# A change to a kernel

A Trainium2 kernel in raw Bass. Each change is traced through the code before it is run; then its result is given, and at the end why.

## The inputs

From the reference program:

~~~python
D_MODEL = 2048
BATCH = 1
SEQ = 512
DEPTH = 1
DEC_BATCH = 1
DEC_SEQ = 32
PAST_LEN = 512
CHUNK = 64
CONV_DIM = D_MODEL // 2
CONV_WIDTH = 31
GLA_HEADS = 4
GLA_DK = D_MODEL // 16
GLA_DV = D_MODEL // 8
GLA_RANK = 16
GLA_TAU = 16.0
QK_DIM = GLA_HEADS * GLA_DK
V_DIM = GLA_HEADS * GLA_DV
IN_COLS = 2 * CONV_DIM + 2 * QK_DIM + 2 * V_DIM + GLA_RANK
PEER_HEADS = 8
PEER_NKEYS = 128
PEER_TOPK = 16
PEER_DKEY = 256
PEER_BLOCK = 128
N_EXPERTS = PEER_NKEYS * PEER_NKEYS
LN_EPS = 1e-5
ALPHA = (2.0 * DEPTH) ** 0.25
BETA = (8.0 * DEPTH) ** -0.25
kernel_name = 'hymba_conformer_gla_peer_stream'
_drawn_inputs = setup_inputs
def setup_inputs(seed: int = 0) -> dict:
    key = jax.random.key(seed)
    ks = jax.random.split(key, 24)
    nrm = lambda i, shape, s: jax.random.normal(ks[i], shape, jnp.float32) * s
    dsc = D_MODEL ** -0.5
    w_in = jnp.concatenate([
        nrm(0, (DEPTH, D_MODEL, CONV_DIM), dsc * BETA),
        nrm(1, (DEPTH, D_MODEL, CONV_DIM), dsc),
        nrm(2, (DEPTH, D_MODEL, 2 * QK_DIM), dsc),
        nrm(3, (DEPTH, D_MODEL, V_DIM), dsc * BETA),
        nrm(4, (DEPTH, D_MODEL, V_DIM + GLA_RANK), dsc),
    ], axis=-1)
    return {
        'x_prompt': nrm(5, (BATCH, SEQ, D_MODEL), 1.0),
        'x_sample': nrm(6, (DEC_BATCH, DEC_SEQ, D_MODEL), 1.0),
        'state_conv': nrm(7, (DEPTH, DEC_BATCH, CONV_WIDTH - 1, CONV_DIM), 0.5),
        'state_gla': nrm(8, (DEPTH, DEC_BATCH, GLA_HEADS, GLA_DK, GLA_DV), 0.5),
        'w_in': w_in,
        'conv_w': nrm(9, (DEPTH, CONV_WIDTH, CONV_DIM), CONV_WIDTH ** -0.5),
        'conv_b': nrm(10, (DEPTH, CONV_DIM), 0.02),
        'conv_ln_g': 1.0 + nrm(11, (DEPTH, CONV_DIM), 0.02),
        'conv_ln_b': nrm(12, (DEPTH, CONV_DIM), 0.02),
        'gla_gate_w': nrm(13, (DEPTH, GLA_RANK, QK_DIM), GLA_RANK ** -0.5),
        'gla_gate_b': 1.0 + nrm(14, (DEPTH, QK_DIM), 0.1),
        'gla_norm_g': 1.0 + nrm(15, (DEPTH, V_DIM), 0.02),
        'w_out': nrm(16, (DEPTH, D_MODEL, D_MODEL), dsc * BETA),
        'ln1_g': 1.0 + nrm(17, (DEPTH, D_MODEL), 0.02),
        'ln1_b': nrm(18, (DEPTH, D_MODEL), 0.02),
        'peer_w_query': nrm(19, (DEPTH, D_MODEL, PEER_HEADS * PEER_DKEY), dsc),
        'peer_sub_keys': nrm(20, (DEPTH, PEER_HEADS, 2, PEER_NKEYS, PEER_DKEY // 2), (PEER_DKEY // 2) ** -0.5),
        'peer_u': nrm(21, (DEPTH, N_EXPERTS, D_MODEL), dsc),
        'peer_v': nrm(22, (DEPTH, N_EXPERTS, D_MODEL), BETA),
        'ln2_g': 1.0 + nrm(23, (DEPTH, D_MODEL), 0.02),
        'ln2_b': jax.random.normal(jax.random.fold_in(key, 99), (DEPTH, D_MODEL), jnp.float32) * 0.02,
    }
def setup_inputs(seed=0):
    import zlib
    import numpy as np
    out = dict(_drawn_inputs(seed))
    spreads = {}
    factors = {'conv_ln_g': 3.089,
     'conv_ln_b': 3.152,
     'gla_norm_g': 3.164,
     'ln2_g': 2.882,
     'ln2_b': 2.846}
    for name, (base, spread) in spreads.items():
        noise = np.random.default_rng([zlib.crc32(name.encode()), seed]).standard_normal(out[name].shape)
        drawn = base * np.exp(spread * noise) if base else spread * noise
        out[name] = __import__('jax').numpy.asarray(drawn.astype(out[name].dtype))
    for name, factor in factors.items():
        out[name] = (out[name] * factor).astype(out[name].dtype)
    return out
~~~

## The kernel

This version passes the check below. Parts that the changes do not touch are left out, as marked.

~~~python
from contextlib import ExitStack
import numpy as np
import concourse.bass as bass
from concourse import mybir
from concourse.alu_op_type import AluOpType as ALU
F32 = mybir.dt.float32
F32R = mybir.dt.float32r
U32 = mybir.dt.uint32
I32 = mybir.dt.int32
ACT = mybir.ActivationFunctionType
AX = mybir.AxisListType.X
P = 128
TP, TS = 512, 32
T = TP + TS
TH = T // 2
D = 2048
KT = D // P
CONV, CW = 1024, 31
CT = CONV // P
NPAD = CW - 1
EXT = NPAD + TP + NPAD + TS
YL = EXT - NPAD
HEADS, DK, DV, RANK = 4, 128, 256, 16
TAU = 16.0
CH = 64
NC = TP // CH
PH, NKEY, TOPK = 8, 128, 16
TT = 5
EG = 8
NG = NKEY // EG
GC = 32
NGC = T // GC
EPS = 1e-5
ALPHA = 2.0 ** 0.25
AHEAD = 2
LEVELS = (32, 16, 8, 4, 2, 1)
class Counts:
    def __init__(self, eng):
        self.eng, self.base, self.loops = eng, {}, []
    def value(self, sem):
        v = self.base.get(sem.name, 0)
        for reg, per in self.loops:
            if per.get(sem.name, 0):
                v = reg * per[sem.name] + v
        return v
    def inc(self, ins, sem):
        ins.then_inc(sem, 1)
        self.base[sem.name] = self.base.get(sem.name, 0) + 1
    def done(self, ins, sem):
        self.inc(ins, sem)
        self.eng.wait_ge(sem, self.value(sem))
    def lag(self, ins, sem):
        self.inc(ins, sem)
        self.eng.wait_ge(sem, self.value(sem) - 1)
    def loop(self, n, per):
        return _Loop(self, n, per)
class _Loop:
    def __init__(self, c, n, per):
        self.c, self.n, self.per = c, n, {s.name: k for s, k in per.items()}
    def __enter__(self):
        self.fori = self.c.eng.Fori(0, self.n)
        reg = self.fori.__enter__()
        self.before = dict(self.c.base)
        self.c.loops.append((reg, self.per))
        return reg
    def __exit__(self, *e):
        self.c.loops.pop()
        if e[0] is None:
            for name in set(self.c.base) | set(self.per):
                got = self.c.base.get(name, 0) - self.before.get(name, 0)
                assert got == self.per.get(name, 0), (name, got, self.per.get(name, 0))
                self.c.base[name] = self.before.get(name, 0) + self.n * got
        return self.fori.__exit__(*e)
def program(nc, xT, w_in, w_f, w_out, w_q, u_t, v_t, conv_state, conv_w, conv_vec, gla_state,
# ... lines 75 to 77 left out
    with ctx:
        lo0 = -(-nc.sbuf_base // 32) * 32
        def at(name, shape, dt, off):
            return nc.alloc_sbuf_tensor_at(name, shape, dt, offset=lo0 + off)
        def sem(name):
            return ctx.enter_context(nc.semaphore(name))
        ROW = T * 4
        X0, X1 = 0, KT * ROW
        M0, M1 = 2 * KT * ROW, 3 * KT * ROW
        R0 = 4 * KT * ROW
        TILE = KT * P * 4
        C0 = R0 + 6 * TILE
# ... lines 90 to 92 left out
        r1 = at("r1", [P, KT, T], F32, X0)
        mh = at("mh", [P, KT, T], F32R, M0)
        ml = at("ml", [P, KT, T], F32R, M1)
        x_raw = at("x_raw", [P, KT, T], F32, M0)
        wraw = at("wraw", [P, 2, KT, P], F32, R0)
        wh = at("wh", [P, 2, KT, P], F32R, R0 + 2 * TILE)
# ... lines 99 to 105 left out
        lvec = at("lvec", [P, 4, KT], F32, C0 + 1696)
        wf_raw = at("wf_raw", [P, KT, RANK], F32, M1)
        z = at("z", [P, 6, T], F32, M0)
        bcum = at("bcum", [P, T], F32, M0 + 6 * ROW)
        keep = at("keep", [P, T], F32, M0 + 7 * ROW)
        state = at("state", [P, NC + 1, DV], F32, M1)
        kdN = at("kdN", [CH, NC + 1, P], F32, M1 + 9216)
        dist0 = at("dist0", [P, T], F32, M1 + 9216 + 4608)
        qe = [at(f"qe{u}", [P, T], F32, M0 + (14 + u) * ROW) for u in range(2)]
        ke = [at(f"ke{u}", [P, T], F32, M1 + (14 + u) * ROW) for u in range(2)]
        masks = at("masks", [CH, 7, CH], F32, S0)
        gw = at("gw", [RANK, HEADS, P], F32, S0 + 1792)
# ... lines 118 to 123 left out
        dist = [dist0, dist1]
        stmp = at("stmp", [CH, NC + 1, CH], F32, M1 + 9216)
        hf = at("hf", [P, CT, T], F32, M1 + CT * ROW)
        E0 = M0 + CT * ROW
        ext = at("ext", [P, 2, EXT], F32, E0)
        csum1 = at("csum1", [P, T], F32, E0 + 2 * EXT * 4)
        csum2 = at("csum2", [P, T], F32, E0 + 2 * EXT * 4 + ROW)
        E1 = E0 + 2 * EXT * 4 + 2 * ROW
        cst = at("cst", [P, CT, NPAD], F32, E1)
        cpo = at("cpo", [P, 2, CT, NPAD], F32, E1 + CT * NPAD * 4)
        assert E1 + 3 * CT * NPAD * 4 <= M0 + 14 * ROW
        yb = [at("yb0", [P, YL], F32, S0 + 6016), at("yb1", [P, YL], F32, S0 + 8320)]
        yfb = at("yfb", [P, 2, T], F32, S0 + 10624)
        csq = at("csq", [P, 2, T], F32, M1 + 14 * ROW)
        yf = at("yf", [P, CT, T], F32, M1)
        sum1 = at("sum1", [P, T], F32, S0 + 9344)
        sum2 = at("sum2", [P, T], F32, S0 + 11520)
        sq = at("sq", [P, T], F32, S0 + 13696)
        tmp = [at(f"tmp{u}", [P, T], F32, S0 + 15872 + u * ROW) for u in range(2)]
        x2t = [at(f"x2t{u}", [P, T], F32, S0 + u * ROW) for u in range(4)]
        SC = 4
        qT = at("qT", [P, 2, T], F32, M0)
        skT = at("skT", [P, 2 * PH, P], F32, M0 + 2 * ROW)
        o = M1
        sc = at("sc", [P, SC, TT, P], F32, o); o += SC * TT * P * 4
        scw = at("scw", [P, TT, P], F32, o); o += TT * P * 4
        cand = at("cand", [P, TT, 256], F32, o); o += TT * 1024
        candw = at("candw", [P, TT, 256], F32, o); o += TT * 1024
        oh = at("oh", [P, TT, 16, 16], F32, o); o += TT * 1024
        sv = at("sv", [P, 2, TT, 16], F32, o); o += 640
        si = at("si", [P, 2, TT, 16], U32, o); o += 640
        sif = at("sif", [P, 2, TT, 16], F32, o); o += 640
        bs = at("bs", [P, TT, 16], F32, o); o += 320
        pos = at("pos", [P, TT, 16], U32, o); o += 320
        pab = at("pab", [P, 2, TT, 16], U32, o); o += 640
        pabf = at("pabf", [P, 2, TT, 16], F32, o); o += 640
        assert o <= M1 + KT * ROW, o - M1
        picks = at("picks", [P, 3, TT, PH, 16], F32, S0)
        gsum = at("gsum", [P, TT * PH], F32, S0 + 7680)
        picksT = at("picksT", [P, 3, T], F32, S0 + 7840)
        gate_h = at("gate_h", [P, T], F32R, S0 + 14368)
        gate_l = at("gate_l", [P, T], F32R, S0 + 14368 + ROW)
        hb = at("hb", [P, 2, 2, T], F32, M0)
        gst = at("gst", [P, P, GC], F32, M0 + 4 * ROW)
        OH = 2 * 4 * P * 4
        oneAh = at("oneAh", [P, 2, 4, P], F32R, M1)
        oneAl = at("oneAl", [P, 2, 4, P], F32R, M1 + OH)
        oneB = at("oneB", [P, 2, 4, P], F32R, M1 + 2 * OH)
        Wh = [at(f"Wh{v}", [P, EG, T], F32R, X0 + v * KT * ROW) for v in range(2)]
        Wl = [at(f"Wl{v}", [P, EG, T], F32R, X0 + v * KT * ROW + EG * ROW) for v in range(2)]
        acc = at("acc", [P, KT, T], F32, M1)
        gt = at("gt", [P, NGC, EG, GC], F32, S0)
        hg = at("hg", [P, EG, T], F32, M0 + 4 * ROW)
        wt = [at(f"wt{v}", [P, T], F32, S0 + EG * ROW + v * ROW) for v in range(2)]
        fsum1 = at("fsum1", [P, T], F32, M0)
        fsum2 = at("fsum2", [P, T], F32, M0 + ROW)
        fsq = [at(f"fsq{u}", [P, T], F32, M0 + (2 + u) * ROW) for u in range(2)]
        ps = ctx.enter_context(nc.psum_tensor("ps", [P, 8, 512], F32))
        x_in = [sem(f"x_in{i}") for i in range(4)]
        consts_in, wf_in, keys_in = sem("consts_in"), sem("wf_in"), sem("sub_keys_in")
        w_in_s = [sem("w_slot0_in"), sem("w_slot1_in")]
        whi, wlo = sem("w_hi_split"), sem("w_lo_split")
        mm = sem("tile_mm_done")
        x_hi, x_lo = sem("x_hi_split"), sem("x_lo_split")
        f_mm, f_out, z_out, ones_set = sem("f_mm"), sem("f_out"), sem("z_out"), sem("ones_set")
        dve, act = sem("dve_step"), sem("act_step")
        gz_mm, soft, gz_ra, gz_rd = sem("gate_mm"), sem("softplus"), sem("gate_read_act"), sem("gate_read_dve")
        vt_mm, vt_out, kt_mm, kt_out = sem("v_turned"), sem("v_out"), sem("k_turned"), sem("k_out")
        dist_s, decay_s, qke, sc_mm, sc_out = (
            sem("distances"), sem("decays"), sem("qk_decayed"), sem("score_mm"), sem("score_out"))
        qb_s, kd_s, p_mm, p_out, o_mm, o_out, rs_mm, head_out = (
            sem("q_from_start"), sem("k_to_end"), sem("kv_mm"), sem("states"), sem("o_mm"), sem("o_out"),
            sem("rms_mm"), sem("head_done"))
        gs_in, st_out = sem("gla_state_in"), sem("gla_state_out")
        cst_in, cst_out = sem("conv_state_in"), sem("conv_state_out")
        sg_s, glu_s, yf_s, csq_s, yf_st, cst_s, cmean_mm, stat_s, ycn_s, ysilu_s, mixh_s, mix_s, mixc_s = (
            sem("gate_sigmoid"), sem("glu_done"), sem("conv_done"), sem("conv_square"), sem("conv_stored"),
            sem("conv_sums"), sem("conv_mean_mm"), sem("conv_stats_moved"), sem("conv_normed"),
            sem("conv_silu"), sem("mix_hi"), sem("head_mix_ready"),
            sem("conv_mix_ready"))
        yf_in = [sem("conv_back0"), sem("conv_back1")]
        r_s, rsq_s, rsq_u, rst_s, rmean_mm, x2n_s, x2a_s, x2h_s, x2_s, sc_set = (
            sem("residual_ready"), sem("residual_square"), sem("residual_square_used"), sem("norm1_sums"),
            sem("norm1_mean_mm"), sem("x2_normed"), sem("x2_scaled"), sem("x2_hi"), sem("x2_ready"),
            sem("score_pad_set"))
        inv_s, root_s = sem("inverse_variance"), sem("inverse_deviation")
        q_out, s_mm, s_out, topk_s, gd_s, ge_s, picks_s, pt_mm, pt_out = (
            sem("q_out"), sem("key_scores"), sem("key_scores_out"), sem("head_picked"), sem("gate_diff"),
            sem("gate_exp"), sem("picks_ready"), sem("picks_turned"), sem("picks_turned_out"))
        oneh, g_mm, g_out = sem("one_hots"), sem("g_mm"), sem("g_out")
        g_st, h_st = sem("g_stored"), [sem("h_stored0"), sem("h_stored1")]
        g_in, h_in = sem("g_group_in"), sem("h_group_in")
        h_out, w_s, y_add, acc_set = sem("gelu_out"), sem("w_ready"), sem("y_added"), sem("acc_set")
        wp_s, wh_s = sem("w_product"), sem("w_hi")
        n2_sq, n2_used, n2_st, n2_mm, n2_dve, n2_pool, n2_out, y_st = (
            sem("norm2_square"), sem("norm2_square_used"), sem("norm2_sums"), sem("norm2_mean_mm"),
            sem("norm2_by_dve"), sem("norm2_by_pool"), sem("norm2_out"), sem("y_stored"))
        POOL_K = range(2, KT, 3)
        NZ, NCV, NO, NQ = 6 * HEADS, 2 * CT, KT, 2 * PH
        A_OUT, A_Q, A_U = NZ + NCV, NZ + NCV + NO, NZ + NCV + NO + NQ
        BLK = 10
        assert BLK * HEADS == A_OUT and 2 * HEADS == CT
        A_V = A_U + NKEY
        U_A, U_B = 4, NGC
        U_C = NKEY // 4 - U_A - U_B
        halves = [slice(h * TH, (h + 1) * TH) for h in range(2)]
        e_state, e_sample = NPAD + TP, NPAD + TP + NPAD
        def n_conv(c):
            return BLK * (c // 2) + 2 * (c % 2)
        def n_head(h, j):
            return BLK * h + 4 + j
        chunks = [(c, c * CH, CH) for c in range(NC)] + [(NC, TP, TS)]
        def parts(a):
            return a.rearrange("p (h t) -> p h t", h=2)
        def zr(u):
            return ps[:, 2 * u:2 * u + 2, 0:TH]
        def yr(u):
            return ps[:, 4 + 2 * u:6 + 2 * u, 0:TH]
        def f(ap):
            return ap.bitcast(F32)
        block = ctx.enter_context(nc.Block())
        @block.sync
        def _(sp):
            def load(dst, src, s):
                sp.dma_start(dst, src).then_inc(s, 16)
            def tile(src, u):
                load(wraw[:, u], src, w_in_s[u])
            def pairs(w):
                return w.rearrange("(n u) p k c -> n u p k c", u=2)
# ... lines 253 to 261 left out
            def stream(src, n0, i0, i1):
                s = pairs(src)
                with sp.Fori(0, i1 - i0) as i:
                    for u in range(2):
                        sp.wait_ge(wlo, i * 2 + (n0 + u - 1))
                        tile(s[bass.ds(i + i0, 1), u].rearrange("o p k c -> (o p) k c"), u)
            stream(w_in, 2, 1, (NZ + NCV) // 2)
            stream(w_out, A_OUT, 0, NO // 2)
            s = pairs(w_q)
            for u in range(2):
                sp.wait_ge(wlo, A_Q + u - 1)
                tile(s[0, u], u)
            sp.wait_ge(mm, A_Q)
            load(skT[:], sub_keys, keys_in)
            stream(w_q, A_Q + 2, 1, NQ // 2)
            stream(u_t, A_U, 0, NKEY // 2)
            gsrc = g_dram.rearrange("c j (g e) t -> g j c (e t)", e=EG)
            hsrc = h_dram.rearrange("(g n) p u t -> g p n (u t)", n=EG // 2)
            vs = v_t.rearrange("(g n u) p k c -> g n u p k c", u=2, n=EG // 2)
            def group_in(g):
                for dst, src, q in ((gt[:].rearrange("p c e t -> p c (e t)"), gsrc, g_in),
                                    (hg[:].rearrange("p (n u) t -> p n (u t)", u=2), hsrc, h_in)):
                    a = src[g] if isinstance(g, int) else src[bass.ds(g, 1)].rearrange("o p n q -> (o p) n q")
                    load(dst, a, q)
            def v_pairs(g, i0, i1):
                with sp.Fori(i0, i1) as i:
                    for u in range(2):
                        sp.wait_ge(wlo, (g * EG + (A_V - 1 + u)) + i * 2)
                        t = vs[bass.ds(g, 1), bass.ds(i, 1), u]
                        tile(t.rearrange("o q p k c -> (o q p) k c"), u)
            sp.wait_ge(g_st, 16 * NGC)
            for v in range(2):
                sp.wait_ge(h_st[v], 16 * (EG // 4))
            group_in(0)
            with sp.Fori(0, NG - 1) as g:
                v_pairs(g, 0, EG // 4)
                sp.wait_ge(w_s, g * EG + EG)
                for v in range(2):
                    sp.wait_ge(h_st[v], 16 * (NKEY // 4))
                group_in(g + 1)
                v_pairs(g, EG // 4, EG // 2)
            with sp.Fori(NG - 1, NG) as g:
                v_pairs(g, 0, EG // 2)
            for k in range(0, KT, 2):
                sp.wait_ge(n2_out, k + 2)
                sp.dma_start(y_out[:, k:k + 2], acc[:, k:k + 2]).then_inc(y_st, 16)
            sp.wait_ge(y_st, 16 * (KT // 2))
        @block.gpsimd
        def _(pool):
            nc.gpsimd.memset(ones[:], 1.0).then_inc(ones_set, 1)
            def lo(n, u, freed):
                pool.wait_ge(whi, n + 1)
                if freed is not None:
                    pool.wait_ge(mm, freed)
                nc.gpsimd.tensor_tensor(wl[:, u], wraw[:, u], f(wh[:, u]), ALU.subtract).then_inc(wlo, 1)
            for u in range(2):
                lo(u, u, None)
            def lo_pairs(i0, i1):
                with pool.Fori(i0, i1) as i:
                    for u in range(2):
                        lo(i * 2 + u, u, i * 2 + (u - 1))
# ... lines 323 to 330 left out
            lo_pairs(A_Q // 2 + 1, A_V // 2 + 1)
            with pool.Fori(1, NKEY // 2) as i:
                for u in range(2):
                    lo(i * 2 + (A_V + u), u, i * 4 + (A_V + 2 * u - 2))
# ... lines 335 to 340 left out
        def _(pe):
            mat = nc.tensor.matmul
            def job(u, n, ah, al, out, waits, first_k=None, ks=range(KT), begin=True, end=True):
                if begin:
                    pe.wait_ge(wlo, n + 1)
                    for s, v in waits:
                        pe.wait_ge(s, v)
                for k in ks:
                    if first_k:
                        first_k(k)
                    for w, m in ((wh, ah), (wh, al), (wl, ah)):
                        for h in range(2):
                            ins = mat(out[:, h], w[:, u, k], m[:, k, halves[h]],
                                      start=(begin and k == ks[0] and w is wh and m is ah),
                                      stop=(end and k == ks[-1] and w is wl))
                if end:
                    ins.then_inc(mm, 1)
            pe.sem_inc(g_mm, AHEAD)
            pe.wait_ge(wf_in, 16)
            for k in range(KT):
# ... lines 361 to 366 left out
            def mean_mm(s1, s2, b, wait, value, done):
                pe.wait_ge(wait, value)
                for j, s in enumerate((s1, s2)):
                    for i in range(2):
                        ins = mat(ps[:, b + 2 * j + i, 0:TH], ones[:], s[:, halves[i]], start=True, stop=True)
                ins.then_inc(done, 1)
            def conv_waits(c, gate):
                if c % 2:
                    return [(sg_s if gate else glu_s, c)]
                return [(z_out, 3 * c if gate else 3 * c - 1)] if c else []
            def conv_piece(h, i):
                if h + 1 == HEADS:
                    return
                c, gate, q = 2 * h + 2 + i // 8, i // 4 % 2, i % 4
                job(gate, n_conv(c) + gate, xh, xl, zr(gate), conv_waits(c, gate),
                    ks=range(4 * q, 4 * q + 4), begin=(q == 0), end=(q == 3))
            def gla(h):
# ... lines 384 to 386 left out
                for i in range(2):
                    ins = mat(ps[:, 4 + i, 0:TH], gw[:, h], flr[:, halves[i]], start=True, stop=True)
                ins.then_inc(gz_mm, 1)
                if h == HEADS - 1:
# ... lines 391 to 442 left out
                pe.wait_ge(p_out, 2 * h + 1)
                mat(ps[:, 4, 0:DV], kdN[0:TS, NC], vN[0:TS, NC], start=True, stop=True).then_inc(p_mm, 1)
                conv_piece(h, 12)
                pe.wait_ge(qb_s, h + 1)
# ... lines 447 to 473 left out
            def w_out_k(k):
                if k >= CT:
                    pe.wait_ge(mix_s, 1 + (k >= 12))
                else:
                    pe.wait_ge(mixc_s, k + 1)
            for u in range(2):
                job(u, A_OUT + u, mh, ml, zr(u), [(stat_s, 1)], w_out_k, ks=range(CT, KT), end=False)
            for k in range(CT):
                for u in range(2):
                    job(u, A_OUT + u, mh, ml, zr(u), [], w_out_k, ks=range(k, k + 1), begin=False, end=(k == CT - 1))
            with pe.Fori(1, NO // 2) as i:
                for u in range(2):
                    job(u, i * 2 + (A_OUT + u), mh, ml, zr(u), [(r_s, i * 2 + (u - 1))])
            mean_mm(sum1, sum2, 4, rst_s, 1, rmean_mm)
            def x2_k(k):
                pe.wait_ge(x2_s, k + 1)
            def q_job(u, n):
                job(u, n + A_Q, xh, xl, zr(u), [(q_out, n - 1)])
            def key_scores(u, n):
                pe.wait_ge(q_out, n + 1)
                if not (isinstance(n, int) and n < 2):
                    pe.wait_ge(s_out, n - 1)
                for tt in range(TT):
                    m = P if tt < 4 else TS
                    o_ps = ps[0:m, 4 + 2 * u, tt * P:tt * P + P] if tt < 4 else ps[0:m, 5 + 2 * u, 0:P]
                    key = skT[:, n] if isinstance(n, int) else skT[:, bass.ds(n, 1)].rearrange("p o c -> p (o c)")
                    ins = mat(o_ps, qT[:, u, tt * P:tt * P + m], key, start=True, stop=True)
                ins.then_inc(s_mm, 1)
            for k in range(KT):
# ... lines 503 to 506 left out
            key_scores(0, 0)
            with pe.Fori(1, NQ // 2) as i:
                q_job(0, i * 2)
                key_scores(1, i * 2 - 1)
# ... lines 511 to 513 left out
            def u_tile(n, u):
                job(u, n + A_U, xh, xl, zr(u), [(h_out, n + 1)])
            def g_group(q, v, bank):
                pe.wait_ge(oneh, q + 1)
                pe.wait_ge(g_out, q + 1)
                for t in range(4):
                    o_ps = ps[:, bank, t * P:(t + 1) * P]
                    mat(o_ps, oneB[:, v, t], oneAh[:, v, t], start=True, stop=False)
                    ins = mat(o_ps, oneB[:, v, t], oneAl[:, v, t], start=False, stop=True)
                ins.then_inc(g_mm, 1)
            pe.wait_ge(q_out, NQ)
            with pe.Fori(0, U_A) as i:
                for w in range(4):
                    u_tile(i * 4 + w, w % 2)
# ... lines 528 to 537 left out
            pe.wait_ge(pt_out, 1)
            with pe.Fori(0, U_B) as i:
                for w in range(4):
                    u_tile(i * 4 + (4 * U_A + w), w % 2)
                    for q in range(2):
                        g_group(i * 8 + (2 * w + q), q, 4 + (2 * w + q) % 4)
            with pe.Fori(0, U_C) as i:
                for w in range(4):
                    u_tile(i * 4 + (4 * (U_A + U_B) + w), w % 2)
            def v_products(v, u, d, e):
                for w, m in ((wh, Wh[v]), (wh, Wl[v]), (wl, Wh[v])):
                    for h in range(2):
                        ins = mat(yr(d)[:, h], w[:, u, d * EG + e], m[:, e, halves[h]],
                                  start=(e == 0 and w is wh and m is Wh[v]), stop=(e == EG - 1 and w is wl))
                return ins
            def v_tile(g, v, i, u):
                pe.wait_ge(wlo, (g * EG + (A_V + u + 1)) + i * 2)
                pe.wait_ge(w_s, g * EG + EG)
                for d in range(2):
                    pe.wait_ge(y_add, g * KT + (i * 4 + (2 * u + d + 1)))
                    for e in range(EG):
                        ins = v_products(v, u, d, e)
                    ins.then_inc(mm, 1)
            def v_group(g, v, i0=0):
                with pe.Fori(i0, EG // 2) as i:
                    for u in range(2):
                        v_tile(g, v, i, u)
# ... lines 565 to 570 left out
                    ins = v_products(0, 0, d, e)
                    if e == EG - 1:
                        ins.then_inc(mm, 1)
            v_tile(0, 0, 0, 1)
            v_group(0, 0, 1)
            v_group(1, 1)
            with pe.Fori(1, NG // 2) as g:
                for v in range(2):
                    v_group(g * 2 + v, v)
            mean_mm(fsum1, fsum2, 4, n2_st, 1, n2_mm)
        @block.scalar
        def _(a):
            C = Counts(a)
            go = nc.scalar.activation
            def hi(n, u, freed):
                a.wait_ge(w_in_s[u], n * 8 + (16 - 8 * u))
                if freed is not None:
                    a.wait_ge(mm, freed)
                go(wh[:, u], wraw[:, u], ACT.Copy).then_inc(whi, 1)
            a.sem_inc(g_out, 4)
            a.sem_inc(h_out, AHEAD)
            for i in range(4):
                a.wait_ge(x_in[i], 16)
                go(xh[:, 4 * i:4 * i + 4], x_raw[:, 4 * i:4 * i + 4], ACT.Copy).then_inc(x_hi, 1)
            hi(0, 0, None)
            hi(1, 1, None)
            a.wait_ge(f_mm, 1)
            go(parts(flr[:]), ps[0:RANK, 4:6, 0:TH], ACT.Copy).then_inc(f_out, 1)
            a.wait_ge(consts_in, 16 * 9)
            def root(buf, n):
                a.wait_ge(inv_s, n + 1)
                go(buf[:], buf[:], ACT.Sqrt).then_inc(root_s, 1)
            def gla_state_in(h):
                a.dma_start(state[:, 0], gla_state[:, h]).then_inc(gs_in, 16)
            gla_state_in(0)
            a.wait_ge(x_lo, 4)
            a.dma_start(cst[:], conv_state).then_inc(cst_in, 16)
            def conv_value(c):
                n = n_conv(c)
                a.wait_ge(mm, n + 1)
                hi(n + 2, 0, None)
            def conv_gate(c):
                n, e = n_conv(c) + 1, c % 2
                a.wait_ge(mm, n + 1)
                if c >= 2:
                    a.wait_ge(yf_s, c - 1)
                go(ext[:, e, NPAD:NPAD + TH], ps[:, 2, 0:TH], ACT.Sigmoid)
                go(ext[:, e, NPAD + TH:e_state], ps[:, 3, 0:TP - TH], ACT.Sigmoid)
                go(ext[:, e, e_sample:EXT], ps[:, 3, TP - TH:TH], ACT.Sigmoid).then_inc(sg_s, 1)
                hi(n + 2, 1, None)
            def conv_square(c):
                a.wait_ge(yf_s, c + 1)
                a.dma_start(yf_dram[c], yfb[:, c % 2]).then_inc(yf_st, 16)
                go(csq[:, c % 2], yfb[:, c % 2], ACT.Square).then_inc(csq_s, 1)
# ... lines 625 to 627 left out
            def gla(h):
                nxt = 2 * h + 2 if h + 1 < HEADS else None
                a.wait_ge(gz_mm, h + 1)
                C.done(go(parts(qe[0][:]), yr(0), ACT.Abs, bias=gb[:, h:h + 1]), gz_ra)
# ... lines 632 to 669 left out
                ins.then_inc(o_out, 1)
                if not nxt:
                    a.wait_ge(st_out, 32 * HEADS)
                    for i in range(2):
# ... lines 674 to 699 left out
            for c in range(CT + 1):
# ... lines 701 to 704 left out
                if c:
                    a.wait_ge(ysilu_s, c)
                    go(mh[:, c - 1], yf[:, c - 1], ACT.Copy).then_inc(mixh_s, 1)
            with C.loop(NO // 2, {}) as i:
                for u in range(2):
                    n = i * 2 + u
                    a.wait_ge(mm, n + (A_OUT + 1))
                    hi(n + (A_OUT + 2), u, None)
                    a.wait_ge(r_s, n + 1)
                    a.wait_ge(rsq_u, n + 1)
# ... lines 715 to 725 left out
            def q_evict(u, n, hi_next):
                a.wait_ge(mm, n + (A_Q + 1))
                if not (isinstance(n, int) and n < 2):
                    a.wait_ge(s_mm, n - 1)
                go(parts(qT[:, u]), zr(u), ACT.Copy).then_inc(q_out, 1)
                if hi_next:
                    hi(n + (A_Q + 2), u, None)
            def score_evict(n, slot, first=False):
                a.wait_ge(s_mm, n + 1)
                if not first:
                    a.wait_ge(topk_s, n - (SC - 1))
                go(sc[:, slot, 0:4].rearrange("p q k -> p (q k)"), ps[:, 4 + 2 * (slot % 2), :], ACT.Copy)
                go(sc[0:TS, slot, 4], ps[0:TS, 5 + 2 * (slot % 2), 0:P], ACT.Copy).then_inc(s_out, 1)
            for n in range(SC):
                q_evict(n % 2, n, True)
                if n:
                    score_evict(n - 1, n - 1, True)
            with a.Fori(1, NQ // SC) as i:
                for j in range(SC):
                    q_evict(j % 2, i * SC + j, True)
                    score_evict(i * SC + (j - 1), (j - 1) % SC)
            score_evict(NQ - 1, SC - 1)
            def u_tile(n, w, first):
                a.wait_ge(mm, n + (A_U + 1))
                if w % 2 == 0 and not first:
                    a.wait_ge(h_st[w // 2], (n - w) * 4)
                C.done(go(parts(hb[:, w // 2, w % 2]), zr(w % 2), ACT.Gelu), h_out)
                hi(n + (A_U + 2), w % 2, None)
            def h_store(i, w):
                d = h_dram[bass.ds(i * 2 + w // 2, 1)] if not isinstance(i, int) else h_dram[2 * i + w // 2:2 * i + w // 2 + 1]
                a.dma_start(d.rearrange("o p u t -> (o p) u t"), hb[:, w // 2]).then_inc(h_st[w // 2], 16)
            def u_four(i, first=False):
                for w in range(4):
                    u_tile(i * 4 + w, w, first)
                    if w % 2:
                        h_store(i, w)
            C.base[h_out.name] = AHEAD
            u_four(0, True)
            with C.loop(U_A - 2, {h_out: 4}) as i:
                u_four(i + 1)
            a.wait_ge(gd_s, 1)
            go(picks[:, 0], picks[:, 0], ACT.Exp).then_inc(ge_s, 1)
            u_four(U_A - 1)
            a.wait_ge(pt_mm, 1)
            for j in range(3):
                go(picksT[:, j, 0:TP], ps[:, 4 + j, :], ACT.Copy)
            go(picksT[:, :, TP:T], ps[:, 7, 0:3 * TS].rearrange("p (a t) -> p a t", a=3), ACT.Copy).then_inc(pt_out, 1)
            def g_evict(c, q, first):
                a.wait_ge(g_mm, c * 8 + (q + 1 + AHEAD))
                if q == 0 and not first:
                    a.wait_ge(g_st, c * 16)
                C.done(go(gst[:, :, 4 * q:4 * q + 4].rearrange("p i t -> p t i"),
                          ps[:, 4 + q % 4, :].rearrange("p (t i) -> p t i", t=4), ACT.Copy), g_out)
            def u_and_g(c, first=False):
                for w in range(4):
                    u_tile((c + U_A) * 4 + w, w, False)
                    if w % 2:
                        h_store(c + U_A, w)
                    for q in range(2):
                        g_evict(c, 2 * w + q, first)
                d = g_dram[bass.ds(c, 1)].rearrange("o j i t -> (o j) i t") if not isinstance(c, int) else g_dram[c]
                a.dma_start(d, gst[:]).then_inc(g_st, 16)
            C.base[g_out.name] = 4
            u_and_g(0, True)
            with C.loop(U_B - 1, {h_out: 4, g_out: 8}) as i:
                u_and_g(i + 1)
            with C.loop(U_C, {h_out: 4}) as i:
                u_four(i + (U_A + U_B))
            for e in range(EG):
                a.wait_ge(wp_s, e + 1)
                go(Wh[0][:, e], wt[e % 2][:], ACT.Copy).then_inc(wh_s, 1)
            with a.Fori(0, (NG - 1) * EG // 2) as i:
                for u in range(2):
                    hi(i * 2 + (A_V + u + 2), u, i * 4 + (A_V + 2 * u + 2))
            for m in range(EG):
                n = (NG - 1) * EG + m
                if m + 2 < EG:
                    hi(A_V + n + 2, m % 2, A_V + 2 * n + 2)
                for k in (2 * m, 2 * m + 1):
                    a.wait_ge(y_add, AHEAD + (NG - 1) * KT + k + 1)
                    if k >= 2:
                        a.wait_ge(n2_used, k - 1)
                    go(fsq[k % 2][:], acc[:, k], ACT.Square).then_inc(n2_sq, 1)
            root(fsum2, HEADS + 2)
            for k in range(KT):
                if k in POOL_K:
                    a.wait_ge(n2_pool, 2 * POOL_K.index(k) + 2)
                else:
                    a.wait_ge(n2_dve, k + 1 - len([j for j in POOL_K if j < k]))
                go(acc[:, k], acc[:, k], ACT.Identity, scale=lvec[:, 2, k:k + 1],
                   bias=lvec[:, 3, k:k + 1]).then_inc(n2_out, 1)
            a.wait_ge(y_st, 16 * (KT // 2))
            a.wait_ge(st_out, 32 * HEADS)
            a.wait_ge(cst_out, 32)
            a.wait_ge(g_st, 16 * NGC)
            for v in range(2):
                a.wait_ge(h_st[v], 16 * (NKEY // 4))
        @block.vector
        def _(v_):
            C = Counts(v_)
            tt_, ts_, stt_, cp = (nc.vector.tensor_tensor, nc.vector.tensor_scalar,
                                  nc.vector.scalar_tensor_tensor, nc.vector.tensor_copy)
            def one(ap):
                return ap.rearrange("p o t -> p (o t)")
            v_.sem_inc(y_add, AHEAD)
            C.base[y_add.name] = AHEAD
            v_.sem_inc(rsq_u, 1)
            C.base[rsq_u.name] = 1
            for i in range(4):
                s = slice(4 * i, 4 * i + 4)
                v_.wait_ge(x_hi, i + 1)
                C.inc(tt_(xl[:, s], x_raw[:, s], f(xh[:, s]), ALU.subtract), x_lo)
            v_.wait_ge(x_lo, 4)
            v_.wait_ge(f_mm, 1)
            C.done(nc.vector.memset(keep[:], 1.0), dve)
            nc.vector.memset(keep[:, 0:TP:CH], 0.0)
# ... lines 842 to 844 left out
            def blocks(ap, l):
                m = LEVELS[l]
                n = (TP if m == CH // 2 else T) // (2 * m)
                return ap[:, 0:n * 2 * m].rearrange("p (n two m) -> p n two m", two=2, m=m), n, m
            def gla(h):
# ... lines 850 to 855 left out
                if h == HEADS - 1:
                    v_.sem_inc(cst_s, 1)
                v_.wait_ge(soft, h + 1)
                C.done(tt_(ke[0][:], bcum[:], qe[0][:], ALU.subtract), dve)
                C.done(nc.vector.tensor_tensor_scan(bcum[:], keep[:], ke[0][:], 0.0, ALU.mult, ALU.add), dve)
                def distances(l):
                    b, n, m = blocks(bcum, l)
                    d, _, _ = blocks(dist[l % 2], l)
                    mid = b[:, :, 0, m - 1:m].to_broadcast([P, n, m])
                    tt_(d[:, :, 0], mid, b[:, :, 0], ALU.subtract)
                    C.done(tt_(d[:, :, 1], b[:, :, 1], mid, ALU.subtract), dist_s)
# ... lines 867 to 931 left out
            def glu(c):
                e = c % 2
                v_.wait_ge(mm, n_conv(c) + 1)
                v_.wait_ge(sg_s, c + 1)
                for r, src in ((slice(NPAD, NPAD + TH), ps[:, 0, 0:TH]),
                               (slice(NPAD + TH, e_state), ps[:, 1, 0:TP - TH])):
                    tt_(ext[:, e, r], src, ext[:, e, r], ALU.mult)
                r = slice(e_sample, EXT)
                C.done(tt_(ext[:, e, r], ps[:, 1, TP - TH:TH], ext[:, e, r], ALU.mult), glu_s)
# ... lines 941 to 959 left out
            def norm_stats(n, s1, s2, t, sums):
                C.done(ts_(parts(s1[:]), sums(0), 1.0 / n, None, ALU.mult), dve)
                C.done(tt_(t[:], s1[:], s1[:], ALU.mult), dve)
                C.done(stt_(parts(s2[:]), sums(1), 1.0 / n, parts(t[:]), ALU.mult, ALU.subtract), dve)
                C.done(ts_(s2[:], s2[:], 0.0, EPS, ALU.max, ALU.add), dve)
                C.done(nc.vector.reciprocal(s2[:], s2[:]), inv_s)
                v_.wait_ge(root_s, C.base[inv_s.name])
# ... lines 967 to 992 left out
            C.done(nc.vector.memset(sum2[:], 0.0), dve)
            with C.loop(NO // 2, {dve: 4, r_s: 2, rsq_u: 2}) as i:
                for u in range(2):
                    n = bass.ds(i * 2 + u, 1)
# ... lines 997 to 1001 left out
                    C.done(tt_(sum2[:], sum2[:], sq[:], ALU.add), rsq_u)
            v_.sem_inc(rst_s, 1)
            C.done(nc.vector.memset(sc[:], 0.0), sc_set)
            v_.wait_ge(rmean_mm, 1)
# ... lines 1006 to 1014 left out
            LOWEST = -3.0e38
# ... lines 1016 to 1029 left out
            for h in range(PH):
# ... lines 1031 to 1038 left out
                cp(picks[:, 0, :, h], bs[:])
                ts_(pab[:, 0], pos[:], 4, None, ALU.logical_shift_right)
                C.done(ts_(pab[:, 1], pos[:], 15, None, ALU.bitwise_and), dve)
                C.done(cp(pabf[:], pab[:]), dve)
                flat = [P, TT * 16, 16]
# ... lines 1044 to 1049 left out
            g2 = picks[:, 0].rearrange("p t h k -> p (t h) k")
            C.done(cp(gsum[:], g2[:, :, 0]), dve)
            gs_b = gsum[:].unsqueeze(2).to_broadcast([P, TT * PH, 16])
            C.done(tt_(g2, g2, gs_b, ALU.subtract), gd_s)
            v_.wait_ge(ge_s, 1)
            C.done(nc.vector.tensor_reduce(gsum[:], g2, AX, ALU.add), dve)
            C.done(nc.vector.reciprocal(gsum[:], gsum[:]), dve)
            C.done(tt_(g2, g2, gs_b, ALU.mult), picks_s)
            v_.wait_ge(pt_out, 1)
            C.done(cp(gate_h[:], picksT[:, 0]), dve)
            C.done(tt_(gate_l[:], picksT[:, 0], f(gate_h[:]), ALU.subtract), dve)
            with C.loop(T // 8, {oneh: 2}) as i:
                for u in range(2):
                    v_.wait_ge(g_mm, i * 2 + (u + 1))
                    for t in range(4):
                        tok = bass.ds(i * 8 + (4 * u + t), 1)
                        ts_(oneAh[:, u, t], iota[:], picksT[:, 1, tok], f(gate_h[:, tok]), ALU.is_equal, ALU.mult)
                        ts_(oneAl[:, u, t], iota[:], picksT[:, 1, tok], f(gate_l[:, tok]), ALU.is_equal, ALU.mult)
                        ins = ts_(oneB[:, u, t], iota[:], picksT[:, 2, tok], None, ALU.is_equal)
                    C.inc(ins, oneh)
            v_.wait_ge(g_mm, T // 4 + AHEAD)
            with C.loop(KT, {dve: 2}) as k:
                kk = bass.ds(k, 1)
                C.done(ts_(one(acc[:, kk]), one(f(xh[:, kk])), ALPHA, None, ALU.mult), dve)
                C.done(stt_(one(acc[:, kk]), one(f(xl[:, kk])), ALPHA, one(acc[:, kk]), ALU.mult, ALU.add), dve)
            v_.sem_inc(acc_set, 1)
            def make_w(g, v, es):
                for j, e in enumerate(es):
                    v_.wait_ge(g_in, g * 16 + 16)
                    v_.wait_ge(h_in, g * 16 + 16)
                    gate = gt[:, :, e].rearrange("p c o t -> p c (o t)")
                    hh = one(hg[:, e]).rearrange("p (c t) -> p c t", c=NGC)
                    C.lag(tt_(wt[j][:].rearrange("p (c t) -> p c t", c=NGC), hh, gate, ALU.mult), dve)
                for j, e in enumerate(es):
                    C.lag(cp(one(Wh[v][:, e]), wt[j][:]), dve)
                v_.wait_ge(dve, C.value(dve))
                for j, e in enumerate(es):
                    C.inc(tt_(one(Wl[v][:, e]), wt[j][:], one(f(Wh[v][:, e])), ALU.subtract), w_s)
                v_.wait_ge(w_s, C.value(w_s))
            def add_y(g, i, u):
                for d in range(2):
                    v_.wait_ge(mm, (g * KT + (A_V + 2 * u + d + 1)) + i * 4)
                    dd = bass.ds(i * 4 + (2 * u + d), 1)
                    a_ = parts(one(acc[:, dd]))
                    C.done(tt_(a_, a_, yr(d), ALU.add), y_add)
# ... lines 1095 to 1097 left out
            def w_lo(e):
                v_.wait_ge(wh_s, e + 1)
                C.inc(tt_(Wl[0][:, e], wt[e % 2][:], f(Wh[0][:, e]), ALU.subtract), w_s)
            for e in range(EG):
                if e >= 2:
                    v_.wait_ge(w_s, e - 1)
                C.inc(tt_(wt[e % 2][:].rearrange("p (c t) -> p c t", c=NGC),
                          hg[:, e].rearrange("p (c t) -> p c t", c=NGC), gt[:, :, e], ALU.mult), wp_s)
                if e:
                    w_lo(e - 1)
            w_lo(EG - 1)
            v_.wait_ge(w_s, EG)
            def v_group(g, v):
                with C.loop(EG // 4, {y_add: 4}) as i:
                    for u in range(2):
                        add_y(g, i, u)
                with C.loop(EG // 4, {y_add: 4, dve: 8, w_s: 4}) as i:
                    for u in range(2):
                        make_w(g + 1, 1 - v, [bass.ds(i * 4 + (2 * u + j), 1) for j in range(2)])
                        add_y(g, i + EG // 4, u)
            with C.loop(NG // 2 - 1, {y_add: 2 * KT, dve: 32, w_s: 2 * EG}) as g:
                for v in range(2):
                    v_group(g * 2 + v, v)
# ... lines 1121 to 1123 left out
            for k in range(KT):
# ... lines 1125 to 1129 left out
                C.done(tt_(fsum2[:], fsum2[:], fsq[k % 2][:], ALU.add), n2_used)
            v_.sem_inc(n2_st, 1)
            v_.wait_ge(n2_mm, 1)
            norm_stats(D, fsum1, fsum2, fsq[0], yr)
            for k in range(KT):
                if k not in POOL_K:
                    C.done(tt_(acc[:, k], acc[:, k], fsum1[:], ALU.subtract), dve)
                    C.inc(tt_(acc[:, k], acc[:, k], fsum2[:], ALU.mult), n2_dve)
def _tiles(w, cols):
    n = w.shape[1] // cols
    return np.ascontiguousarray(w.reshape(-1, P, n, cols).transpose(2, 1, 0, 3))
def _by_feature(a):
    return np.ascontiguousarray(a.T.reshape(-1, P, a.shape[0]).transpose(1, 0, 2))
def _level_masks():
    s, t = np.arange(CH)[:, None], np.arange(CH)[None, :]
    m = [((s // l) % 2 == 0) & (t // l == s // l + 1) for l in LEVELS] + [s == t]
    return np.ascontiguousarray(np.stack(m, 1).astype(np.float32))
def kernel(x_prompt, x_sample, state_conv, state_gla, w_in, conv_w, conv_b, conv_ln_g, conv_ln_b,
           gla_gate_w, gla_gate_b, gla_norm_g, w_out, ln1_g, ln1_b, peer_w_query, peer_sub_keys,
           peer_u, peer_v, ln2_g, ln2_b):
    import concourse.bacc as bacc
    from concourse.bass_utils import run_bass_kernel_spmd
    w_in = np.asarray(w_in)[0]
    QK, V = HEADS * DK, HEADS * DV
# ... lines 1154 to 1161 left out
    def vec(a):
        return np.asarray(a)[0].reshape(-1, P).T
# ... lines 1164 to 1189 left out
    args = [nc.dram_tensor("in_" + n, a.shape, F32, kind="ExternalInput").ap() for n, a in ins.items()]
    args += [nc.dram_tensor("out_" + n, s, F32, kind="ExternalOutput").ap() for n, s in outs.items()]
    args.append(nc.dram_tensor("g_scratch", (NGC, P, P, GC), F32, kind="Internal").ap())
    args.append(nc.dram_tensor("h_scratch", (NKEY // 2, P, 2, T), F32, kind="Internal").ap())
    args.append(nc.dram_tensor("conv_scratch", (CT, P, T), F32, kind="Internal").ap())
# ... lines 1195 to 1197 left out
    def rows(a):
        return np.ascontiguousarray(np.asarray(a).transpose(2, 1, 0).reshape(1, 1, NPAD, CONV))
    def states(a):
        return np.ascontiguousarray(np.asarray(a).transpose(1, 0, 2))[None, None]
# ... lines 1202 to 1204 left out
~~~

## The check

Each version is built for the chip and then run in the instruction-level simulator with its race detector on. The run must end, and the outputs must be finite and agree with the reference within bounds. A version can fail by a data race, a semaphore race, a deadlock, NaN or inf, wrong values, a read of memory that it has not written, or a refusal by the build. The simulator fills memory that was never written with NaN and refuses most reads of bytes that still belong to an earlier tile.

## Change 1, to the kernel above

~~~diff
--- before.py
+++ after.py
@@ -164,8 +164,8 @@
         gate_h = at("gate_h", [P, T], F32R, S0 + 14368)
         gate_l = at("gate_l", [P, T], F32R, S0 + 14368 + ROW)
         hb = at("hb", [P, 2, 2, T], F32, M0)
-        gst = at("gst", [P, P, GC], F32, M0 + 4 * ROW)
         OH = 2 * 4 * P * 4
+        gst = [at("gst0", [P, P, GC], F32, M0 + 4 * ROW), at("gst1", [P, P, GC], F32, M1 + 3 * OH)]
         oneAh = at("oneAh", [P, 2, 4, P], F32R, M1)
         oneAl = at("oneAl", [P, 2, 4, P], F32R, M1 + OH)
         oneB = at("oneB", [P, 2, 4, P], F32R, M1 + 2 * OH)
@@ -211,7 +211,7 @@
             sem("q_out"), sem("key_scores"), sem("key_scores_out"), sem("head_picked"), sem("gate_diff"),
             sem("gate_exp"), sem("picks_ready"), sem("picks_turned"), sem("picks_turned_out"))
         oneh, g_mm, g_out = sem("one_hots"), sem("g_mm"), sem("g_out")
-        g_st, h_st = sem("g_stored"), [sem("h_stored0"), sem("h_stored1")]
+        g_st, h_st = [sem("g_stored0"), sem("g_stored1")], [sem("h_stored0"), sem("h_stored1")]
         g_in, h_in = sem("g_group_in"), sem("h_group_in")
         h_out, w_s, y_add, acc_set = sem("gelu_out"), sem("w_ready"), sem("y_added"), sem("acc_set")
         wp_s, wh_s = sem("w_product"), sem("w_hi")
@@ -289,7 +289,8 @@
                         sp.wait_ge(wlo, (g * EG + (A_V - 1 + u)) + i * 2)
                         t = vs[bass.ds(g, 1), bass.ds(i, 1), u]
                         tile(t.rearrange("o q p k c -> (o q p) k c"), u)
-            sp.wait_ge(g_st, 16 * NGC)
+            for v in range(2):
+                sp.wait_ge(g_st[v], 16 * (NGC // 2 + 1))
             for v in range(2):
                 sp.wait_ge(h_st[v], 16 * (EG // 4))
             group_in(0)
@@ -589,6 +590,7 @@
                 go(wh[:, u], wraw[:, u], ACT.Copy).then_inc(whi, 1)
             a.sem_inc(g_out, 4)
             a.sem_inc(h_out, AHEAD)
+            a.sem_inc(g_st[1], 16)
             for i in range(4):
                 a.wait_ge(x_in[i], 16)
                 go(xh[:, 4 * i:4 * i + 4], x_raw[:, 4 * i:4 * i + 4], ACT.Copy).then_inc(x_hi, 1)
@@ -770,25 +772,27 @@
             for j in range(3):
                 go(picksT[:, j, 0:TP], ps[:, 4 + j, :], ACT.Copy)
             go(picksT[:, :, TP:T], ps[:, 7, 0:3 * TS].rearrange("p (a t) -> p a t", a=3), ACT.Copy).then_inc(pt_out, 1)
-            def g_evict(c, q, first):
+            def g_evict(c, b, q, stored):
                 a.wait_ge(g_mm, c * 8 + (q + 1 + AHEAD))
-                if q == 0 and not first:
-                    a.wait_ge(g_st, c * 16)
-                C.done(go(gst[:, :, 4 * q:4 * q + 4].rearrange("p i t -> p t i"),
+                if q == 0 and stored is not None:
+                    a.wait_ge(g_st[b], stored)
+                C.done(go(gst[b][:, :, 4 * q:4 * q + 4].rearrange("p i t -> p t i"),
                           ps[:, 4 + q % 4, :].rearrange("p (t i) -> p t i", t=4), ACT.Copy), g_out)
-            def u_and_g(c, first=False):
+            def u_and_g(c, b, stored=None):
                 for w in range(4):
                     u_tile((c + U_A) * 4 + w, w, False)
                     if w % 2:
                         h_store(c + U_A, w)
                     for q in range(2):
-                        g_evict(c, 2 * w + q, first)
+                        g_evict(c, b, 2 * w + q, stored)
                 d = g_dram[bass.ds(c, 1)].rearrange("o j i t -> (o j) i t") if not isinstance(c, int) else g_dram[c]
-                a.dma_start(d, gst[:]).then_inc(g_st, 16)
+                a.dma_start(d, gst[b][:]).then_inc(g_st[b], 16)
             C.base[g_out.name] = 4
-            u_and_g(0, True)
-            with C.loop(U_B - 1, {h_out: 4, g_out: 8}) as i:
-                u_and_g(i + 1)
+            u_and_g(0, 0)
+            assert U_B % 2 == 1
+            with C.loop(U_B // 2, {h_out: 8, g_out: 16}) as i:
+                for b in (1, 0):
+                    u_and_g(i * 2 + (2 - b), b, i * 16 + 16)
             with C.loop(U_C, {h_out: 4}) as i:
                 u_four(i + (U_A + U_B))
             for e in range(EG):
@@ -817,7 +821,8 @@
             a.wait_ge(y_st, 16 * (KT // 2))
             a.wait_ge(st_out, 32 * HEADS)
             a.wait_ge(cst_out, 32)
-            a.wait_ge(g_st, 16 * NGC)
+            for v in range(2):
+                a.wait_ge(g_st[v], 16 * (NGC // 2 + 1))
             for v in range(2):
                 a.wait_ge(h_st[v], 16 * (NKEY // 4))
         @block.vector
~~~

### Trace

1. Hunks in order.
 - `gst` becomes two buffers: `gst0` at the old place, M0 + 4*ROW, and `gst1` at M1 + 3*OH.
 - `g_st` becomes two semaphores.
 - Sync waits for `g_st[v]` at 16 * (NGC // 2 + 1) for both v before `group_in(0)`.
 - The scalar engine pre-increments `g_st[1]` by 16.
 - `g_evict` takes a buffer index b and a threshold `stored`; `u_and_g` stores `gst[b]` and increments `g_st[b]`.
 - The loop over chunks goes from U_B - 1 trips of one chunk to U_B // 2 trips of two.
 - The scalar tail waits on both semaphores.

2. Extents. OH = 2*4*128*4 = 4096, so `oneAh`, `oneAl` and `oneB` fill M1+0 to M1+12288. `gst1` starts at M1+12288 and holds 128*32*4 = 16384 bytes, ending at M1+28672. The M1 region holds KT*ROW = 16*2176 = 34816 bytes, so there is room and no overlap with the one-hots. Other names in that range are `scw`, `cand`, `candw`, `oh`, `sv` (top-k work) and `acc` at M1, [P, 16, 544] fp32, 34816 bytes. In `acc`, tile k covers 2176k to 2176k+2176, so `gst1` lies under k = 5 (10880 to 13056) through k = 13 (28288 to 30464).

3. Semaphore counts. NGC = 544/32 = 17 and U_B = 17, so the assert holds and the loop has 8 trips.
 - Chunk 0 uses b=0 and no wait.
 - Trip 0: c=1, b=1 waits `g_st[1]` >= 16, met by the pre-increment; c=2, b=0 waits `g_st[0]` >= 16, which is chunk 0's store.
 - Trip 3: c=7 waits 64 on `g_st[1]`, the preset plus chunks 1, 3, 5; c=8 waits 64 on `g_st[0]`, chunks 0, 2, 4, 6.
 - Trip 7: c=15 waits 128, the preset plus seven stores (1 to 13); c=16 waits 128, the eight stores 0 to 14.
 - Totals: nine stores give 144 on `g_st[0]`; 16 + 8*16 = 144 on `g_st[1]`. Sync and the tail wait for 16*9 = 144. These agree.
 At each wait all earlier increments of that semaphore are needed and only one store per semaphore is in flight, so a wait cannot be met by a different store's partial increments.

4. Loop bookkeeping. `C.loop(U_B // 2, {h_out: 8, g_out: 16})` encloses two `u_and_g`, each with four `u_tile` (`C.done` on h_out) and eight `g_evict` (g_out). 8 and 16 match the assert in `__exit__`. The index i*2 + (2 - b) gives 1, 2 then 3, 4, up to 15, 16. `a.wait_ge(g_mm, c * 8 + (q + 1 + AHEAD))` uses the true c, so it is unchanged. `u_tile` keeps its threshold `(n - w) * 4`.

5. Does the first write of `gst1` come before the top-k work has finished reading those bytes? Vector finishes top-k before `C.done(tt_(g2, g2, gs_b, ALU.mult), picks_s)`, with completion waits in order. The transposes that increment `pt_mm` are in lines 528-537, partly left out, but they turn the finished picks. Scalar does `a.wait_ge(pt_mm, 1)` before `u_and_g`. On the printed lines this direction closes, and chunk 1's first write comes later still.

6. Does the last use of `gst1` end before `acc` is written? The last user of b=1 is chunk 15: its evictions, then `a.dma_start(d, gst[b][:]).then_inc(g_st[b], 16)`, which reads M1+12288 to M1+28672. Vector writes `acc` after `v_.wait_ge(g_mm, T // 4 + AHEAD)` = 138, followed at once by `C.done(ts_(one(acc[:, kk]), one(f(xh[:, kk])), ALPHA, None, ALU.mult), dve)`.

7. What `g_mm` >= 138 implies. The preset is AHEAD = 2, so all 136 groups are complete. Group q=135 waits `pe.wait_ge(g_out, q + 1)`, 136; g_out was preset by 4, so 132 evictions are complete: those of chunks 0 to 15 (128) and q = 0 to 3 of chunk 16. Chunk 15's evictions are therefore complete, and the scalar writes to `gst1` are ordered before `acc`. Its store was issued before chunk 16's evictions, in scalar program order. Issue is not completion: the Trainium skill's DMA page says HWDGE completion is not first-in first-out per issuing engine, and only the full 16 on the semaphore shows the transfer is done.

8. Does any wait on that chain cover the store of chunk 15? Its increment raises `g_st[1]` from 128 to 144. The waits for 144 are Sync's before `group_in(0)` and scalar's at the tail. Vector does not wait on Sync's loads before setting `acc`; its `g_in` waits come later. Scalar in chunk 16 waits `g_st[0]` >= 128, chunk 14's store. `u_tile` in chunk 16, n=80, waits `h_st[0]` >= 320: twenty h stores, i = 0 to 19, the last issued inside chunk 15 ahead of the g store; w=2 waits `h_st[1]` >= 320, likewise issued earlier. None of these observes the g store of chunk 15.

9. So the DMA read of `gst1` and vector's writes of `acc[:, 5]` to `acc[:, 13]` have no ordering. In the former code this could not arise, since `gst` lay under `hg`, whose only refill is `group_in`, behind Sync's `g_st` wait; moving the second buffer under `acc` leaves vector without any such wait. Two u tiles and four evictions usually pass between store issue and 138, so values may well come out right; that is timing and not order. The race detector looks at order.

10. Remaining places. `gst0` keeps the former protection: Sync's waits on both semaphores precede `group_in(0)`. Operand legality is unchanged: the same ACT Copy from PSUM to an fp32 SBUF view and the same store shape. No deadlock: every threshold is reachable as counted in step 3.

11. Forecast: the single fault is the unordered pair, chunk 15's store out of `gst1` against vector's initial write of `acc`. It is missing on every schedule as an ordering edge, so a data race is expected to be reported first; counts, space and operands hold.

Verdict before the run: it fails with a data race (chance of passing: 5 in 100).

### Result

The version failed with a data race.

~~~text
RaceCondition: Single-core race (core 0)
WRITE(acc_134) without proper synchronization with prior op READ(gst1_126) that updates g_stored1 to 144, but this WRITE only waited on g_stored1 >= 128. The prior op is SDMA packets on HWDGE queue of Activation (qActDynamicHW) engines 0,1,2,3,4,5,6,7,8,9,10,11,12,13,14,15 (#80 on engine 0).
Prior Instruction I-9703 : ACT DMACopy out=[dt.float32@g_scratch_set:R[Activation_tmp_9701][[4096, 128], [1, 4096]], R64[Activation_bcreg1_lo:Activation_bcreg1_hi]] in=[dt.float32@gst1_126_set:[[4096, 128], [1, 4096]], R64[Activation_bcreg1_lo:Activation_bcreg1_hi]] queue=qActDynamicHW mode=Copy oob_is_err=True cce_op=AluOpType.bypass single_packet=False ant_dge_precooked=True  update:S[g_stored1]+=16
Current Instruction I-14359 : DVE TensorScalarPtr out=[dt.float32@acc_134_set:R[DVE_tmp_14357][[8704, 128], [1, 544]]] in=[dt.float32@xh_49_set:R[DVE_tmp_14360][[8704, 128], [1, 544]], 1.189207115002721] op0=AluOpType.mult reverse0=False op1=AluOpType.bypass reverse1=False apply_transpose=False is_tensor_scalar_addr=False is_scalar_tensor_tensor=False is_tensor_tensor_scan=False negate_second_output=False  update:S[dve_step]++1
~~~

## Trying a fix

Steps 7 to 9 found this fault: the store that raises `g_stored1` to 144 is chunk 15's read of `gst1_126`, and the DVE write of `acc_134` has only 128 covered. Vector itself needs a wait for 144 ahead of its first `acc` write.

~~~diff
--- before.py
+++ after.py
@@ -1074,4 +1074,5 @@
                     C.inc(ins, oneh)
             v_.wait_ge(g_mm, T // 4 + AHEAD)
+            v_.wait_ge(g_st[1], 16 * (NGC // 2 + 1))
             with C.loop(KT, {dve: 2}) as k:
                 kk = bass.ds(k, 1)
~~~

The preset 16 plus eight stores of 16 make exactly 144, so the wait covers every read of `gst1` and no later increment exists. Chunk 15's store waits for nothing that vector does after this point, so no deadlock arises. `gst0` lies outside `acc` and keeps Sync's wait. What remains is a second fault hidden behind the first, perhaps in a left-out line, which seems unlikely. Chance of passing: 93 in 100.

The patched version passed the check.

The run confirms that the added wait closes the race and that its threshold is reachable, and the check found no second fault behind it; the patched version was not run on a chip. The patch cures the fault and keeps both buffers. It gives up the overlap of chunk 15's store with vector's set of `acc`, tiles 0 to 4, 14 and 15 included, though those lie outside `gst1`. The try said that vector itself needs the wait ahead of its first `acc` write. The rule asks for less: the wait is owed before the write of tile 5, the first over bytes of `gst1`, and another engine's wait for 144 would serve too if vector's write were ordered after it.

## Why change 1 failed

The rule is the Trainium skill's on DMA engines: only the full completion count shows that a transfer has ended, so proof that a store was issued does not free its source bytes.

Before the change the single `gst` lay under `hg`, not under `acc`, and Sync waited `sp.wait_ge(g_st, 16 * NGC)` before `group_in(0)` filled `hg`.

By that rule a chip is exposed too: a late store could carry `acc` values into `g_scratch`. Not run.

The trace in hindsight. Steps 6 to 8 decided it, and they hold: 132 evictions are proven at vector's first `acc` write, and no wait on that path reaches the final count of `g_st[1]`.

One list is short: step 2 names only the top-k tensors and `acc` in the range of `gst1`, but `ml`, `kdN`, `dist0`, `yf` and `hf` are also placed over bytes of it. They serve earlier phases, and the verdict does not rest on them. The recount holds: `gst1` under tiles 5 to 13, 8 loop trips, 144 on each semaphore, 320 on `h_st`.

Step 5 rests partly on the left-out transposes and says so. The pass of the patched version settles, in the simulator, the doubts on space, the loop counts, the top-k bytes and the reachability of the waits. Step 9's remark that values may come out right was not tested.

To carry over. When an engine later writes over bytes that a DMA reads, look for a wait on the full count of the last such DMA on the path to the first write over those bytes; a wait showing that the DMA was issued is not enough.
